# A change to a kernel

A Trainium2 kernel in Tile. Each change is traced through the code before it is run; then its result is given, and at the end why.

## The inputs

From the reference program:

~~~python
D_MODEL = 1024
BATCH = 1
SEQ = 256
DEPTH = 2
N_MEM = 256
D_MIX = D_MODEL
CONV_HEADS = 4
CONV_DIM = D_MIX // 4
CONV_WIDTH = 3
REC_HEADS = 4
REC_DIM = D_MIX // 2
REC_HEAD_DIM = REC_DIM // REC_HEADS
REC_EXPAND = 128
REC_FDIM = REC_HEADS * REC_EXPAND
CHUNK = 64
POOL_DIM = D_MIX - CONV_DIM - REC_DIM
POOL_WINDOWS = (2, 4, 8, 16)
POOL_GROUP = POOL_DIM // len(POOL_WINDOWS)
D_IN = 3 * CONV_DIM + 2 * REC_FDIM + 2 * REC_DIM + POOL_DIM
CA_HEADS = 4
CA_HEAD_DIM = D_MODEL // CA_HEADS
D_FF = 2816
ALPHA = (2.0 * DEPTH) ** 0.25
BETA = (8.0 * DEPTH) ** -0.25
LN_EPS = 1e-5
RMS_EPS = 1e-6
HEAD_DIM = 64
ROPE_THETA = 10000.0
EPS = 1e-6
Q_BLOCK = 128
A_HEADS = 4
MOBA_BLOCK = 256
MOBA_TOPK = 3
B_HEADS = 8
B_KV_HEADS = 2
WINDOW = 128
C_HEADS = 4
C_HALF = HEAD_DIM // 2
N_BRANCH = 3
CONV_W = 3
A_W = A_HEADS * HEAD_DIM
B_QW = B_HEADS * HEAD_DIM
B_KVW = B_KV_HEADS * HEAD_DIM
C_W = C_HEADS * HEAD_DIM
IN_COLS = sum(IN_SIZES)
_drawn_inputs = setup_inputs
def setup_inputs(seed=0):
    out = dict(first_inputs(seed))
    for name, value in second_inputs(seed + 1).items():
        if name != "x":
            out[name + "_2"] = value
    return out
def setup_inputs(seed=0):
    import zlib
    import numpy as np
    out = dict(_drawn_inputs(seed))
    spreads = {}
    factors = {'rec_norm_g': 8.0,
     'pool_scale': 8.0,
     'attn_norm_2': 2.759,
     'qn_a_2': 8.0,
     'kn_a_2': 8.0,
     'qn_b_2': 8.0,
     'kn_b_2': 8.0,
     'sinks_2': 5.985,
     'qn_c_2': 6.21,
     'kn_c_2': 5.924,
     'lam_k1_2': 6.246,
     'subln_2': 4.83,
     'mlp_norm_2': 3.692,
     'conv_b_2': 6.39}
    for name, (base, spread) in spreads.items():
        noise = np.random.default_rng([zlib.crc32(name.encode()), seed]).standard_normal(out[name].shape)
        drawn = base * np.exp(spread * noise) if base else spread * noise
        out[name] = __import__('jax').numpy.asarray(drawn.astype(out[name].dtype))
    for name, factor in factors.items():
        out[name] = (out[name] * factor).astype(out[name].dtype)
    return out
~~~

## The kernel

This version passes the check below. Parts that the changes do not touch are left out, as marked.

~~~python
from contextlib import ExitStack
import numpy as np
import concourse.bass as bass
import concourse.tile as tile
from concourse import mybir
from concourse.masks import make_identity
F32 = mybir.dt.float32
F32R = mybir.dt.float32r
U8 = mybir.dt.uint8
AF = mybir.ActivationFunctionType
OP = mybir.AluOpType
AX = mybir.AxisListType
PSUM = bass.MemoryType.PSUM
D = 1024
DEPTH = 2
DFF = 2816
NC_FF = DFF // 256
# ... lines 18 to 24 left out
def _slabs(w, kts=None):
    k, n = w.shape
    kts = list(range(k // 128)) if kts is None else list(kts)
    t = w.reshape(k // 128, 128, n // 512, 512)[kts]
    t = t.reshape(len(kts) // 2, 2, 128, n // 512, 512).transpose(3, 0, 2, 1, 4)
    return t.reshape(-1, 128, 1024)
# ... lines 31 to 39 left out
def _ffn_slabs(gate, up, down, depth):
    k = gate.shape[0]
    both = np.concatenate([gate.reshape(k, NC_FF, 1, 256), up.reshape(k, NC_FF, 1, 256)], axis=2)
    g = _slabs(both.reshape(k, NC_FF * 512)).reshape(NC_FF, 4, 128, 1024)
    d = down.reshape(NC_FF, 2, 128, 1024)
    return np.concatenate([(g if kind == "G" else d)[c] for kind, c in _ffn_order(depth)], axis=0)
def _qb_perm():
    cols = []
    for j in range(4):
        for h in (j, 4 + j):
            cols.extend(range(64 * h, 64 * h + 64))
    return np.array(cols)
# ... lines 52 to 54 left out
def _pack(i):
    f = np.float32
    a = {}
    w = []
    for l in range(DEPTH):
# ... lines 60 to 68 stand in the diff
    r = np.arange
    for l in range(DEPTH):
        wi = i["w_in_2"][l]
        comp = r(256).reshape(4, 2, 32).transpose(1, 0, 2).reshape(-1)
        head = np.concatenate([r(0, 512), r(512, 768), r(1280, 1536), qb, 1536 + comp, 1792 + comp])
        w.append(_slabs(wi[:, head]))
        w.append(_slabs256(wi[:, 2048:2304]))
        w.append(_slabs(wi[:, 2304:5376]))
        wp = np.concatenate([i["w_pb_2"][l][_qb_perm()], i["w_pa_2"][l], i["w_pc_2"][l]], axis=0)
        w.append(_slabs(wp))
        w.append(_slabs(i["w_out_2"][l]))
        w.append(_ffn_slabs(i["w_up_2"][l][:, :DFF], i["w_up_2"][l][:, DFF:], i["w_down_2"][l], MLP_DEPTH))
    a["w_stream"] = np.concatenate(w, axis=0)
    a["x"] = i["x"].reshape(2, 128, D)
    a["mem"] = i["mem"].reshape(2, 128, D)
    a["ln_gb"] = np.stack([i["ln_g"].reshape(DEPTH * 4, D), i["ln_b"].reshape(DEPTH * 4, D)], axis=1)
    def cols(v):
        return np.swapaxes(v.reshape(DEPTH, -1, 128), 1, 2)
    cw = i["conv_w"].reshape(DEPTH, 3, 2, 128).transpose(0, 3, 2, 1).reshape(DEPTH, 128, 6)
    a["cols1"] = np.concatenate([cw, cols(i["pool_scale"]), cols(i["rec_norm_g"])], axis=2)
    a["rec_lb"] = i["rec_lb"].reshape(DEPTH, 4, 128).transpose(2, 0, 1)
# ... lines 90 to 96 left out
    cv = np.concatenate([i["conv_w_2"], i["conv_b_2"][:, None, :]], axis=1)
    cv = cv.reshape(DEPTH, 4, 2, NC_FF, 2, 128).transpose(0, 5, 3, 2, 4, 1)
# ... lines 99 to 108 left out
    band = np.zeros((128, 4, 160), f)
# ... lines 110 to 138 left out
class Chain:
    def __init__(self, kern, gen):
        self.k, self.gen, self.ready, self.done = kern, gen, kern.t, False
    def step(self):
        k = self.k
        outer, k.mark = k.mark, k.t
        try:
            d = next(self.gen)
        except StopIteration:
            d, self.done = None, True
        if d is None or self.done:
# ... lines 150 to 154 left out
        else:
            self.ready = max(k.t, k.when[d.tensor.name])
# ... lines 157 to 160 left out
class Engine:
    def __init__(self, kern, key, eng):
        self.k, self.key, self.eng = kern, key, eng
    def __getattr__(self, name):
# ... lines 165 to 170 stand in the diff
        return call
class Engines:
    def __init__(self, kern, nc):
        self.tensor = Engine(kern, "pe", nc.tensor)
        self.scalar = Engine(kern, "act", nc.scalar)
        self.vector = Engine(kern, "dve", nc.vector)
        self.gpsimd = Engine(kern, "pool", nc.gpsimd)
        self.sync = Engine(kern, "sp", nc.sync)
# ... lines 179 to 185 stand in the diff
        self.tc, self.ins, self.out = tc, ins, out
        self.raw_nc = tc.nc
        self.nc = Engines(self, tc.nc)
        self.debug = debug
        self.nblocks = nblocks
        self.small = ctx.enter_context(tc.tile_pool(name="small", bufs=1))
        self.big = ctx.enter_context(tc.tile_pool(name="big", bufs=self.SLOTS))
        self.mid = ctx.enter_context(tc.tile_pool(name="mid", bufs=12))
        self.banks = ctx.enter_context(tc.tile_pool(name="banks", bufs=8, space=PSUM))
        ctx.enter_context(tc.manual_schedule())
        self.mark = 0.0
        self.free = dict.fromkeys(("pe", "act", "dve", "pool", "sp", "dma"), 0.0)
        self.when = {}
        self.read = {}
        self.by = {}
        self.psum = set()
# ... lines 202 to 205 left out
        self.nload = 0
        self.nprep = 0
        self.live = 0
        self.ring = 12
        self.nblk = 0
        self.used = 0
        self.half = ([], [])
# ... lines 213 to 218 stand in the diff
        return self.mid.tile([128, 512], dtype, tag="m", name=name)
    def tiny(self, shape, name, bufs=2, dtype=F32, tag=None):
        return self.small.tile(shape, dtype, tag=tag or name, name=name, bufs=bufs)
    def bank(self, name):
        t = self.banks.tile([128, 512], F32, tag="p", name=name)
        self.psum.add(t.tensor.name)
        return t
    @property
    def t(self):
        return self.free["pe"]
# ... lines 229 to 234 stand in the diff
        if name == "dma_start":
            start = max(self.free["dma"], self.t, self.when.get(names[1], 0.0))
            size = 4e-6 * float(np.prod(aps[0].shape))
            self.free["dma"] = start + size / 0.33
            end = start + 2.0 + size / 0.33
            self.when[names[0]] = end
            return
        for n in names:
            if self.by.get(n) != key:
                start = max(start, self.when.get(n, 0.0))
        start = max(start, self.read.get(names[0], 0.0))
# ... lines 246 to 261 left out
        self.free[key] = end
        for n in names[1:]:
            self.read[n] = max(end, self.read.get(n, 0.0))
        end += self.LATENCY[key]
# ... lines 266 to 273 stand in the diff
            self.nload += 1
    def prep_one(self):
        nc = self.nc
        n = self.nprep
        self.load_more()
        hi, lo = self.b4("wh", F32R), self.b4("wl", F32R)
        raw = self.raw.pop(n)
        for e in ("act", "dve"):
            self.free[e] = max(self.free[e], self.t - 1.0)
        mark = self.mark
        nc.scalar.activation(hi, raw, AF.Copy)
        nc.vector.tensor_tensor(lo, raw, hi.bitcast(F32), OP.subtract)
        self.mark = mark
        self.blk[n] = (hi, lo)
        self.nprep += 1
        self.live += 1
        self.load_more()
    def prep_more(self):
        while self.nprep < self.nblocks and self.live < self.ring:
            spare = self.nprep - self.used
            if spare >= 5 and self.free["dve"] > self.t + 0.3:
                break
            self.prep_one()
    def take(self, k):
        b = list(range(self.nblk, self.nblk + k))
        self.nblk += k
        return b
    def spawn(self, gen):
        c = Chain(self, gen)
        self.chains.append(c)
        return c
# ... lines 305 to 316 left out
    def idle(self, until=None):
# ... lines 318 to 320 left out
        assert nxt, ("nothing left to wait for", self.pos, self.live, self.ring, self.nprep, self.nblocks)
# ... lines 322 to 352 left out
    def phase(self, a, b, free=False):
        assert len(a) == len(b)
        end = len(self.half[0]) + len(a)
        if free:
            end += 99
        self.ends.extend([end] * len(a))
        self.half[0].extend(a)
        self.half[1].extend(b)
# ... lines 361 to 407 left out
    def linear(self, xf, nchunk, blocks, done, deps=None):
        segs = []
        for c in range(nchunk):
            cell = {}
            def out(cell=cell):
                if "p" not in cell:
                    cell["p"] = self.bank("lin")
                return cell["p"]
            for s in range(2):
                units = [(blocks[4 * c + k // 2], 512 * (k % 2), 512, lambda k=k: xf(k), out, k == 0, k == 7)
                         for k in range(4 * s, 4 * s + 4)]
                post = (lambda c=c, cell=cell: done(c, cell.pop("p"))) if s else None
                segs.append(Seg(units, deps[s] if deps and c == 0 else None, post))
        return segs
    def transposes(self, src, n, k=None):
# ... lines 423 to 426 left out
    def split(self, xt, j0, ps, n):
        nc = self.nc
        xh = xt[:, 0, j0:j0 + n, :].rearrange("p a b -> p (a b)")
        xl = xt[:, 1, j0:j0 + n, :].rearrange("p a b -> p (a b)")
        nc.scalar.activation(xh, ps, AF.Copy)
        nc.vector.tensor_tensor(xl, ps, xh.bitcast(F32), OP.subtract)
    def split_scaled(self, xt, j0, ps, g, n):
# ... lines 434 to 437 left out
        xh = xt[:, 0, j0:j0 + n, :].rearrange("p a b -> p (a b)")
        xl = xt[:, 1, j0:j0 + n, :].rearrange("p a b -> p (a b)")
        nc.scalar.activation(xh, y, AF.Copy)
        nc.vector.tensor_tensor(xl, y, xh.bitcast(F32), OP.subtract)
    def new_xt(self, name):
        return [self.b4(name, F32R).rearrange("p (s k t) -> p s k t", s=2, k=4) for _ in range(2)]
    @staticmethod
    def xget(xt):
        return lambda k: (xt()[k // 4][:, 0, k % 4, :], xt()[k // 4][:, 1, k % 4, :])
    def rsqrt(self, v, n):
        self.nc.gpsimd.tensor_tensor(v, v, self.neghalf[:, :n], OP.pow)
    def to_xt(self, src, xt, q):
        tp = self.transposes(lambda j: src[:, 512 * q + 128 * j:512 * q + 128 * j + 128], 4)
# ... lines 451 to 461 stand in the diff
        nc.vector.memset(self.neghalf, -0.5)
        def const(key, shape, dtype=F32):
            t = sm.tile(shape, dtype, name=key)
# ... lines 465 to 502 stand in the diff
        nc.scalar.activation(t[:, 1:3], t[:, 1:3], AF.Exp)
        nc.vector.tensor_tensor(t[:, 3], t[:, 1], t[:, 2], OP.add)
        nc.vector.reciprocal(t[:, 3], t[:, 3])
        nc.vector.tensor_tensor(t[:, 1], t[:, 1], t[:, 3], OP.mult)
        nc.vector.tensor_tensor(t[:, 2], t[:, 2], t[:, 3], OP.mult)
        nc.vector.tensor_tensor(t[:, 4], t[:, 1], t[:, 2], OP.add)
        nc.vector.tensor_tensor(t[:, 4], t[:, 4], t[:, 1], OP.subtract)
        nc.vector.tensor_scalar(t[:, 5], t[:, 4], -1.0, 1.0, OP.mult, OP.add)
        self.lb, self.oml = t[:, 4], t[:, 5]
    def load_gb(self, idx):
# ... lines 513 to 519 stand in the diff
        nc = self.nc
        g, b = gb
        h = self.h[hf]
        r = self.b4("h")
        c = self.b4("lnc")
        v = self.tiny([128, 8], "lnv")
        s1, nm, sq, ve = v[:, 0:2], v[:, 2:3], v[:, 3:5], v[:, 5:6]
        sl = [slice(512 * j, 512 * j + 512) for j in range(2)]
        for j, s in enumerate(sl):
            nc.vector.scalar_tensor_tensor(r[:, s], h[:, s], ALPHA * scale, banks[j], OP.mult, OP.add,
                                           accum_out=s1[:, j:j + 1])
        nc.vector.tensor_scalar(nm, s1[:, 0:1], s1[:, 1:2], -1.0 / D, OP.add, OP.mult)
        for j, s in enumerate(sl):
            nc.scalar.activation(c[:, s], r[:, s], AF.Square, bias=nm, accum_out=sq[:, j:j + 1])
        for j, s in enumerate(sl):
            nc.vector.scalar_tensor_tensor(r[:, s], r[:, s], nm, g[:, s], OP.add, OP.mult)
        nc.vector.tensor_scalar(ve, sq[:, 0:1], sq[:, 1:2], 1.0 / D, OP.add, OP.mult)
        nc.vector.tensor_scalar(ve, ve, 1e-5 * scale * scale, None, OP.add)
# ... lines 538 to 546 left out
    def feed(self, hf, src, m, cols=None):
        nc = self.nc
        xt = self.xt[hf] = self.new_xt("x")
# ... lines 550 to 555 left out
        def rest():
            yield m[1]
            out(1)
            if cols is not None:
                rs = self.rs[hf] = self.tiny([128, 1], "rs", 4)
# ... lines 561 to 565 left out
        self.next[hf][1] = self.spawn(rest())
    def then(self, hf, gen):
        self.next[hf] = [None, None]
        self.next[hf][0] = self.spawn(gen)
# ... lines 570 to 580 left out
    def ffn_phase(self, hidden, finish, depth):
# ... lines 582 to 587 left out
        for hf in range(2):
# ... lines 589 to 596 left out
            for kind, c in order:
                bl = blocks[kind, c]
# ... lines 599 to 642 left out
    def ffn(self, idx, cols=None):
# ... lines 644 to 647 left out
    def mixer(self, l):
# ... lines 649 to 654 left out
            def f(c, ps):
                if c == 0:
                    zfq[hf] = self.b4("zfq")
                    nc.scalar.activation(zfq[hf][:, :512], ps, AF.Sigmoid)
                elif c == 1:
                    nc.scalar.activation(zfq[hf][:, 512:], ps, AF.Copy)
                    chains["s", hf] = self.spawn(self.scores(hf, l, zfq[hf]))
                elif c == 2:
                    vg[hf] = self.b4("vg")
                    nc.scalar.activation(vg[hf][:, :512], ps, AF.Copy)
                elif c == 3:
                    nc.scalar.activation(vg[hf][:, 512:], ps, AF.Sigmoid)
                    chains["r", hf] = self.spawn(self.recur(hf, l, chains, vg))
                elif c == 4:
                    zc[hf] = self.b4("zc")
                    nc.scalar.activation(zc[hf][:, :512], ps, AF.Copy)
                else:
                    nc.vector.tensor_tensor(zc[hf][:, 512:768], zc[hf][:, 256:512], ps[:, 0:256], OP.mult)
                    nc.scalar.activation(zc[hf][:, 768:1024], ps[:, 256:512], AF.Copy)
                    chains["c", hf] = self.spawn(self.conv_pool(hf, l, zc))
            return f
        bl = self.take(24)
# ... lines 677 to 681 left out
        bl = self.take(8)
        banks = [[], []]
        def done_out(hf):
            def f(c, ps):
                banks[hf].append(ps)
                if c == 1:
                    self.then(hf, self.layer_norm(hf, banks[hf], 1.0, gb))
# ... lines 689 to 701 left out
    def scores(self, hf, l, zfq):
# ... lines 703 to 729 left out
        ps = self.bank("lev")
        product(ps)
        nc.vector.tensor_tensor(qk[:, :512], qk[:, :512], ft[:, :512], OP.mult)
        at = At(self.mark)
# ... lines 734 to 736 left out
        while m <= 64:
# ... lines 738 to 759 left out
            else:
                for b in range(nb):
                    s0, t0 = 2 * m * b, 2 * m * b + m
# ... lines 763 to 773 left out
    def recur(self, hf, l, chains, vg):
        nc = self.nc
        yield from self.wait(chains, [("s", hf)])
# ... lines 777 to 779 left out
        ps = self.bank("o")
# ... lines 781 to 785 left out
        on = self.b4("on")
# ... lines 787 to 799 left out
    def conv_pool(self, hf, l, zcs):
# ... lines 801 to 807 left out
        src = [zc[:, 512:640], zc[:, 640:768], zc[:, 0:128], zc[:, 128:256]]
# ... lines 809 to 825 left out
        ps = self.bank("pool")
# ... lines 827 to 840 left out
        ps = self.bank("pool2")
# ... lines 842 to 847 left out
    def mem_kv(self, l):
        nc = self.nc
        mt = [None, None]
        tok = []
        for mh in range(2):
            mm = self.b4("mem")
            nc.gpsimd.dma_start(mm, self.ins["mem"][mh])
# ... lines 855 to 858 left out
        def mem_in(mh):
            mt[mh] = self.new_xt("memt")
            yield tok[mh]
            for q in range(2):
                self.to_xt(tok[mh], mt[mh], q)
        mc = [self.spawn(mem_in(mh)) for mh in range(2)]
        def k_chain(mh, c, kt):
            yield kt
            tp = self.transposes(lambda j: kt[:, 128 * j:128 * j + 128], 4)
            if self.kT[c] is None:
                self.kT[c] = self.b4("kT").rearrange("p (a s) -> p a s", a=4)
            nc.scalar.activation(self.kT[c][:, :, 128 * mh:128 * mh + 128],
                                 tp.rearrange("p (a s) -> p a s", a=4), AF.Copy)
        def done_k(mh):
            def f(c, ps):
                kt = self.b4("ktok")
# ... lines 875 to 892 stand in the diff
        self.ot = [None, None]
        ch = {}
        kch = self.kch
        def attend(hf, c, qt):
# ... lines 897 to 901 left out
            while not all(k in kch and kch[k].done and kch[k].ready <= self.t for k in ((0, c), (1, c))):
# ... lines 903 to 909 left out
            mx = self.tiny([128, 6], "camx")
            nc.vector.tensor_reduce(mx[:, 0:2], ps.rearrange("p (e s) -> p e s", e=2), axis=AX.X, op=OP.max)
            nc.vector.tensor_scalar(mx[:, 2:4], mx[:, 0:2], -1.0 / 16, None, OP.mult)
            p = self.b4("cap")
            for e in range(2):
                s = slice(256 * e, 256 * e + 256)
                nc.scalar.activation(p[:, s], ps[:, s], AF.Exp, bias=mx[:, 2 + e:3 + e], scale=1.0 / 16,
                                     accum_out=mx[:, 4 + e:5 + e])
            nc.vector.reciprocal(mx[:, 4:6], mx[:, 4:6])
            for e in range(2):
                s = slice(256 * e, 256 * e + 256)
                nc.vector.tensor_scalar(p[:, s], p[:, s], mx[:, 4 + e:5 + e], None, OP.mult)
            yield None
            tp = self.transposes(lambda j: p[:, 128 * j:128 * j + 128], 4)
# ... lines 924 to 929 stand in the diff
                    j = 2 * e + d
                    for s in range(2):
# ... lines 932 to 935 left out
            if self.ot[hf] is None:
                self.ot[hf] = self.new_xt("ot")
            self.split(self.ot[hf][c], 0, ps, 4)
        def done_q(hf):
            def f(c, ps):
                qt = self.b4("qt")
                nc.scalar.activation(qt[:, :512], ps, AF.Copy)
                ch[hf, c] = self.spawn(attend(hf, c, qt))
            return f
# ... lines 945 to 950 stand in the diff
        banks = [[], []]
        def done_o(hf):
            def f(c, ps):
                banks[hf].append(ps)
                if c == 1:
                    self.then(hf, self.layer_norm(hf, banks[hf], 1.0, gb))
            return f
        self.phase(*[self.linear(self.xget(lambda hf=hf: self.ot[hf]), 2, bl, done_o(hf),
                                 [lambda hf=hf, c=c: [ch.get((hf, c))] for c in range(2)]) for hf in range(2)])
        yield True
    def consts2(self):
        nc, ins = self.nc, self.ins
        self.amask = self.const("amask", [128, 256])
        self.rope = []
        for hf in range(2):
            t = self.tiny([128, 192], f"rope{hf}", 2, tag="sh4")
            nc.gpsimd.dma_start(t, ins["rope"][hf])
            self.rope.append(t)
        self.cols2 = []
        for l in range(DEPTH):
            t = self.small.tile([128, 17], F32, name=f"cols2{l}")
            nc.gpsimd.dma_start(t, ins["cols2"][l])
            self.cols2.append(t)
    def consts2_layer(self, l):
        nc, ins = self.nc, self.ins
# ... lines 976 to 978 left out
        src = ins["rows2"]
        nc.gpsimd.dma_start(rows, bass.AP(tensor=src.tensor, offset=src.offset + l * 776, ap=[[0, 128], [1, 776]]))
# ... lines 981 to 984 left out
        for hf in range(2):
# ... lines 986 to 994 left out
        self.sinks = rows[:, o:o + 8]
        lt = self.tiny([128, 2, 32], "lamt", bufs=1)
# ... lines 997 to 999 left out
        ls = self.tiny([128, 3], "lams", bufs=1)
        nc.vector.tensor_reduce(ls[:, 0:2], lt, axis=AX.X, op=OP.add)
        nc.scalar.activation(ls[:, 0:2], ls[:, 0:2], AF.Exp)
        nc.vector.tensor_tensor(ls[:, 2:3], ls[:, 1:2], ls[:, 0:1], OP.subtract)
        nc.vector.tensor_scalar(ls[:, 2:3], ls[:, 2:3], LAM_INIT[l], None, OP.subtract)
        self.neglam = ls[:, 2:3]
# ... lines 1006 to 1023 stand in the diff
        nc = self.nc
        n = nh * w
        tmp = self.b4("rt")
        sq, t = tmp[:, :n], tmp[:, 512:512 + n]
        ss = self.tiny([128, 16], "hss")
        nc.scalar.activation(sq, ps, AF.Square, scale=self.rs[hf])
        nc.vector.tensor_reduce(ss[:, :nh], sq.rearrange("p (h d) -> p h d", h=nh), axis=AX.X, op=OP.add)
        nc.vector.tensor_scalar(ss[:, :nh], ss[:, :nh], 1.0 / w, 1e-6, OP.mult, OP.add)
        self.rsqrt(ss[:, :nh], nh)
        yield None
        nc.vector.tensor_scalar(ss[:, :nh], ss[:, :nh], self.rs[hf], None, OP.mult)
# ... lines 1035 to 1037 left out
        for (h0, h1, tb) in tabs:
# ... lines 1039 to 1044 left out
            nc.vector.tensor_tensor(sw[:, :, hw:], tt[:, :, :hw], sb[:, :, hw:], OP.mult)
            nc.vector.tensor_tensor(oo, oo, sw, OP.add)
    def mixer2(self, l):
# ... lines 1048 to 1053 stand in the diff
        def tab(kind, hf, qk):
            return self.tab[kind, hf][:, :, qk, :]
# ... lines 1056 to 1062 stand in the diff
            if tl not in self.qk2[hf]:
                self.qk2[hf][tl] = self.b4("qkT")
            dst = self.qk2[hf][tl][:, o0:o0 + n]
            nc.scalar.activation(dst, tp[:, :n], AF.Copy)
# ... lines 1067 to 1072 stand in the diff
                    self.v2[hf] = self.b4("v2")
                    nc.scalar.activation(self.v2[hf][:, 0:256], ps[:, 0:256], AF.Copy, scale=self.rs[hf])
                    nc.scalar.activation(self.v2[hf][:, 256:384], ps[:, 384:512], AF.Copy, scale=self.rs[hf])
                    ch["kb", hf] = self.spawn(qk_chain(hf, ps[:, 256:384], 2, 64, [(0, 2, tab("b", hf, 1))], "kb"))
                    ch["a", hf] = self.spawn(self.attn_a(hf, ch))
                elif c == 2:
                    ch["qb", hf] = self.spawn(qk_chain(hf, ps, 8, 64, [(0, 8, tab("b", hf, 0))], "qb"))
                    ch["b", hf] = self.spawn(self.attn_b(hf, ch))
                elif c == 3:
                    ch["qc", hf] = self.spawn(qk_chain(hf, ps, 16, 32, [(0, 8, tab("c", hf, 0)), (8, 16, tab("c", hf, 1))], "c"))
                elif c == 4:
                    nc.scalar.activation(self.v2[hf][:, 384:640], ps[:, 0:256], AF.Copy, scale=self.rs[hf])
                    ch["c", hf] = self.spawn(self.attn_c(hf, ch))
                else:
# ... lines 1087 to 1093 stand in the diff
        b3 = self.take(24)
        both = []
        for hf in range(2):
            xf = self.xget(lambda hf=hf: self.xt[hf])
            d = done(hf)
            segs = self.linear(xf, 4, b1, d, self.on_x(hf))
# ... lines 1100 to 1107 left out
            segs += self.linear(xf, 6, b3, lambda c, ps, d=d: d(c + 5, ps))
            both.append(segs)
        self.phase(*both)
        yield True
        wb = self.take(8)
# ... lines 1113 to 1123 stand in the diff
            yf = self.xget(lambda hf=hf: self.yt[hf])
            for n in range(2):
                cell = {}
                def out(br, cell=cell):
                    if br not in cell:
                        cell[br] = self.bank("br")
                    return cell[br]
                def part(brs, n=n, hf=hf, cell=cell):
                    g = self.gate[hf]
                    s = slice(512 * n, 512 * n + 512)
                    if self.mg[hf] is None:
                        self.mg[hf] = self.b4("mg")
                    mg = self.mg[hf]
# ... lines 1137 to 1148 stand in the diff
                    return (wb[4 * n + k // 2], 512 * (k % 2), 512, lambda k=k: yf(k),
                            lambda br=br: out(br), k == k0, k == k1)
                segs.append(Seg([mk(k, 1, 0, 3) for k in range(4)], lambda deps=deps: deps("b"), lambda part=part: part((1,))))
# ... lines 1152 to 1154 left out
        self.phase(*both)
        yield True
        bl = self.take(8)
        banks = [[], []]
        def done_out(hf):
# ... lines 1160 to 1169 stand in the diff
            self.yt[hf] = self.new_xt("yt")
        return self.yt[hf]
    def wait(self, ch, keys):
        while not all(k in ch and ch[k].done and ch[k].ready <= self.t for k in keys):
            yield 0.3
# ... lines 1175 to 1180 stand in the diff
                nc.tensor.matmul(ps[:, nk * i + 128 * kh:nk * i + 128 * kh + 128],
                                 q[r0:r0 + nr, qc:qc + 128], k[kh][r0:r0 + nr, kc:kc + 128],
                                 start=True, stop=True)
        n = len(heads)
        p3 = ps[:, :n * nk].rearrange("p (h s) -> p h s", h=n)
        own = p3[:, :, 128 * hf:128 * hf + 128]
        nc.vector.tensor_tensor(own, own, self.amask[:, 0:128][:, None, :].to_broadcast([128, n, 128]), OP.add)
        if window and hf:
            pv = p3[:, :, 0:128]
            nc.vector.tensor_tensor(pv, pv, self.amask[:, 128:256][:, None, :].to_broadcast([128, n, 128]), OP.add)
        return p3
    def pv(self, hf, p3, n, w, vcol):
        nc = self.nc
        nk = hf + 1
        tiles = [(i, kh) for i in range(n) for kh in range(nk)]
        pT = self.b4("pT")
        for g in range(0, len(tiles), 4):
            grp = tiles[g:g + 4]
            tp = self.transposes(lambda j: p3[:, grp[j][0], 128 * grp[j][1]:128 * grp[j][1] + 128], len(grp))
            nc.scalar.activation(pT[:, 128 * g:128 * (g + len(grp))], tp[:, :128 * len(grp)], AF.Copy)
        yield None
        ps = self.bank("pvo")
        for x, (i, kh) in enumerate(tiles):
            nc.tensor.matmul(ps[:, w * i:w * i + w], pT[:, 128 * x:128 * x + 128],
                             self.v2[kh][:, vcol(i):vcol(i) + w], start=(kh == 0), stop=(kh == nk - 1))
        self.po = ps
    def y_out(self, hf, on, kt0, n, g=None):
# ... lines 1208 to 1210 left out
        if g is None:
            self.split(yt[kt0 // 4], kt0 % 4, tp[:, 0:128 * n], n)
        else:
            self.split_scaled(yt[kt0 // 4], kt0 % 4, tp[:, 0:128 * n], g, n)
    def softmax_group(self, p3, n, nk, scale, sink=None, norm=True):
# ... lines 1216 to 1222 stand in the diff
            nc.vector.tensor_scalar(nm, m, -scale, None, OP.mult)
        else:
            nc.vector.scalar_tensor_tensor(m, m, scale, sink, OP.mult, OP.max)
# ... lines 1226 to 1234 stand in the diff
        return pv, sm
    def head_out(self, on, po, slots, sm):
        n, st = len(slots), slots[1] - slots[0] if len(slots) > 1 else 1
        o = on.rearrange("p (h d) -> p h d", d=64)[:, slots[0]:slots[-1] + 1:st]
        self.nc.vector.tensor_tensor(o, po[:, :64 * n].rearrange("p (h d) -> p h d", h=n),
                                     sm[:, :, None].to_broadcast([128, n, 64]), OP.mult)
    def attn_a(self, hf, ch):
        yield from self.wait(ch, [("qa", 0), ("qa", hf)])
        nk = 128 * (hf + 1)
        q = self.qk2[hf][0]
# ... lines 1245 to 1252 stand in the diff
        yield from self.y_out(hf, on, 4, 2)
    def attn_b(self, hf, ch):
        yield from self.wait(ch, [("kb", 0), ("kb", hf), ("qb", hf)])
        nk = 128 * (hf + 1)
        q = self.qk2[hf][0][:, 512:]
        ks = [self.qk2[j][1][:, 512:640] for j in range(hf + 1)]
        on = self.k2("bon")
# ... lines 1260 to 1267 stand in the diff
        yield from self.y_out(hf, on, 0, 4)
    def attn_c(self, hf, ch):
        nc = self.nc
        yield from self.wait(ch, [("qc", 0), ("qc", hf)])
        nk = 128 * (hf + 1)
        q = self.qk2[hf][1]
# ... lines 1274 to 1281 stand in the diff
            yield None
            yield from self.pv(hf, pv, 1, 64, lambda i: 384 + 64 * h)
# ... lines 1284 to 1286 left out
        ss = self.tiny([128, 4], "css")
        nc.vector.tensor_tensor(sq, v, v, OP.mult)
        nc.vector.tensor_reduce(ss, sq, axis=AX.X, op=OP.add)
        nc.vector.tensor_scalar(ss, ss, 1.0 / 64, 1e-6, OP.mult, OP.add)
        self.rsqrt(ss, 4)
        nc.vector.tensor_tensor(v, v, ss[:, :, None].to_broadcast([128, 4, 64]), OP.mult)
        yield from self.y_out(hf, on, 6, 2, self.subg)
    def mlp(self, l, last):
        nc = self.nc
        edge = {}
        cv = self.conv2.rearrange("p (c j k) -> p c j k", c=NC_FF, j=4)
        def hidden(hf, ps, hts, c):
            u = self.b4("u")
            nc.scalar.activation(u[:, :512], ps, AF.Copy, scale=self.rs[hf])
            yield u
            while hf == 1 and c not in edge:
# ... lines 1303 to 1313 left out
            if hf == 0:
                e = self.tiny([128, 4, 2], "edge", bufs=6)
                nc.vector.tensor_copy(e, t4[:, :, 126:128])
                edge[c] = e
            else:
                e = edge.pop(c)
                x = self.tiny([128, 4, 3], "edgx", bufs=2)
                nc.vector.tensor_tensor(x[:, :, 0:2], e, w[:, :, 0:1].to_broadcast([128, 4, 2]), OP.mult)
                nc.vector.tensor_tensor(x[:, :, 2], e[:, :, 1], w[:, :, 1], OP.mult)
                nc.vector.tensor_tensor(y[:, :, 0:2], y[:, :, 0:2], x[:, :, 0:2], OP.add)
                nc.vector.tensor_tensor(y[:, :, 0], y[:, :, 0], x[:, :, 2], OP.add)
            yield None
            s = self.k2("ms")[:, 0:256].rearrange("p (j t) -> p j t", j=2)
            nc.scalar.activation(s, y[:, 0:2, :], AF.Silu)
# ... lines 1328 to 1332 left out
            hts.append(ht)
        def finish(hf, banks):
# ... lines 1335 to 1345 stand in the diff
    def program(self):
        for l in range(DEPTH):
            self.ring = 12
            yield from self.ffn(4 * l)
            self.ring = 11
            yield from self.mixer(l)
            yield from self.cross(l)
            self.ring = 12
            if l < DEPTH - 1:
                yield from self.ffn(4 * l + 3)
        self.consts2()
        self.consts2_layer(0)
        yield from self.ffn(4 * DEPTH - 1, self.cols2[0][:, 0:8])
        for l in range(DEPTH):
            self.ring = 9
            yield from self.mixer2(l)
            self.ring = 12
            yield from self.mlp(l, l == DEPTH - 1)
            if l + 1 < DEPTH:
                self.consts2_layer(l + 1)
def _body(tc, ins, out, nblocks, debug=None):
    with ExitStack() as ctx:
        Kernel(ctx, tc, ins, out, nblocks, debug).build()
def kernel(**inputs):
# ... lines 1370 to 1373 left out
    ins = {k: nc.dram_tensor(f"in_{k}_dram", a.shape, mybir.dt.from_np(a.dtype), kind="ExternalInput").ap()
# ... lines 1375 to 1380 left out
~~~

## The check

Each version is built for the chip and then run in the instruction-level simulator with its race detector on. The run must end, and the outputs must be finite and agree with the reference within bounds. A version can fail by a data race, a semaphore race, a deadlock, NaN or inf, wrong values, a read of memory that it has not written, or a refusal by the build. The simulator fills memory that was never written with NaN and refuses most reads of bytes that still belong to an earlier tile. Tile gives a tile its slot at its first write; tiles of one tag take their slots in the order in which the code first writes them, while other ready work may be reordered; a deadlock over slots is found when the kernel is built.

## Change 1, to the kernel above

~~~diff
--- before.py
+++ after.py
@@ -60,9 +60,11 @@
         w.append(_ffn_slabs(i["ffn1_gate"][l], i["ffn1_up"][l], i["ffn1_down"][l], FFN_DEPTH))
         w.append(_slabs(i["w_in"][l][:, _IN1_COLS]))
         w.append(_slabs(i["ca_k"][l]))
-        w.append(_slabs(i["ca_v"][l]))
+        cv = _slabs(i["ca_v"][l])
+        w.append(cv[:4])
         w.append(_slabs(i["w_out"][l], MIX_ORDER))
         w.append(_slabs(i["ca_q"][l]))
+        w.append(cv[4:])
         w.append(_slabs(i["ca_o"][l]))
         w.append(_ffn_slabs(i["ffn2_gate"][l], i["ffn2_up"][l], i["ffn2_down"][l], FFN_DEPTH))
     qb = 768 + _qb_perm()
@@ -165,6 +167,8 @@
         fn = getattr(self.eng, name)
         def call(*args, **kw):
             r = fn(*args, **kw)
+            if name == "activation":
+                self.k.tables(args[2])
             self.k.issued(self.key, name, [a for a in list(args) + list(kw.values()) if hasattr(a, "tensor")],
                           kw.get("accum_out") is not None)
             return r
@@ -179,7 +183,8 @@
 class Kernel:
     LAG = 3
     RAW = 4
-    SLACK = 0.6
+    SLACK = 0.3
+    HOLDS = 5
     SLOTS = 42
     LATENCY = {"pe": 0.25, "act": 0.25, "dve": 0.2, "pool": 0.25}
     def __init__(self, ctx, tc, ins, out, nblocks, debug=None):
@@ -213,6 +218,8 @@
         self.pos = [0, 0]
         self.ends = []
         self.todo = None
+        self.holds = 0
+        self.table = 0
     def b4(self, name, dtype=F32):
         return self.big.tile([128, 1024], dtype, tag="b", name=name)
     def k2(self, name, dtype=F32):
@@ -229,6 +236,11 @@
     @t.setter
     def t(self, v):
         self.free["pe"] = v
+    def tables(self, func):
+        table = {AF.Exp: 0, AF.Tanh: 0, AF.Sigmoid: 1, AF.Silu: 2}.get(func, self.table)
+        if table != self.table:
+            self.free["act"] += 1.28
+            self.table = table
     def issued(self, key, name, aps, accum):
         names = [a.tensor.name for a in aps]
         start = self.free[key]
@@ -266,8 +278,8 @@
         self.when[names[0]] = max(end, self.when.get(names[0], 0.0))
         self.by[names[0]] = key
         self.mark = max(self.mark, end)
-    def load_more(self):
-        while self.nload < min(self.nblocks, self.nprep + self.RAW):
+    def load_more(self, most=None):
+        while self.nload < min(self.nblocks, most or self.nprep + self.RAW):
             n = self.nload
             self.raw[n] = self.b4("raw")
             self.nc.sync.dma_start(self.raw[n], self.ins["w_stream"][n])
@@ -451,11 +463,11 @@
         self.split(xt[q], 0, tp, 4)
     def setup(self):
         nc, ins, sm = self.nc, self.ins, self.small
-        self.h = [None, None]
+        self.h = [self.b4("h") for _ in range(2)]
         self.xt = [None, None]
-        for hf in range(2):
-            self.h[hf] = self.b4("h")
-            nc.scalar.dma_start(self.h[hf], ins["x"][hf])
+        nc.sync.dma_start(self.h[0], ins["x"][0])
+        self.load_more(2)
+        nc.sync.dma_start(self.h[1], ins["x"][1])
         self.ident = sm.tile([128, 128], F32, name="ident")
         make_identity(nc, self.ident)
         self.neghalf = sm.tile([128, 16], F32, name="neghalf")
@@ -465,38 +477,41 @@
             nc.gpsimd.dma_start(t, ins[key])
             return t
         self.const = const
-        def x_in(hf):
-            yield self.h[hf]
-            self.xt[hf] = self.new_xt("x")
-            for q in range(2):
-                self.to_xt(self.h[hf], self.xt[hf], q)
         self.next = {}
         self.rs = [None, None]
         for hf in range(2):
-            c = self.spawn(x_in(hf))
-            self.next[hf] = [c, c]
+            self.xt[hf] = self.new_xt("x")
+            self.t = max(self.t, self.when[self.h[hf].tensor.name])
+            cs = []
+            for q in range(2):
+                self.to_xt(self.h[hf], self.xt[hf], q)
+                cs.append(self.spawn(iter(())))
+                self.prep_one()
+            self.next[hf] = cs
     def consts1(self):
         ins = self.ins
+        yield 20.0
         lv = self.b4("lv")
-        self.nc.gpsimd.dma_start(lv[:, :768], ins["levels"])
-        self.levels = self.tiny([128, 768], "levels", 1, U8, tag="sh5")
-        self.nc.vector.tensor_copy(self.levels, lv[:, :768])
+        self.nc.sync.dma_start(lv[:, :768], ins["levels"])
         band = self.tiny([128, 640], "band", 1, tag="sh1")
-        self.nc.gpsimd.dma_start(band, ins["band"])
+        self.nc.sync.dma_start(band, ins["band"])
         self.band = band.rearrange("p (g t) -> p g t", g=4)
         self.cols1 = []
         self.wpool = []
         for l in range(DEPTH):
             c = self.small.tile([128, 12], F32, name=f"cols1{l}")
-            self.nc.gpsimd.dma_start(c, ins["cols1"][l])
+            self.nc.sync.dma_start(c, ins["cols1"][l])
             self.cols1.append(c)
         rl = self.small.tile([128, DEPTH, 4], F32, name="reclb")
-        self.nc.gpsimd.dma_start(rl, ins["rec_lb"])
-        self.rl = rl
-    def lower_bound(self):
+        self.nc.sync.dma_start(rl, ins["rec_lb"])
+        yield rl
+        self.levels = self.tiny([128, 768], "levels", 1, U8, tag="sh5")
+        self.nc.vector.tensor_copy(self.levels, lv[:, :768])
+        self.lower_bound(rl)
+    def lower_bound(self, rl):
         nc = self.nc
         t = self.small.tile([128, 6, 4], F32, name="lbt")
-        a0, a1 = self.rl[:, 0, :], self.rl[:, 1, :]
+        a0, a1 = rl[:, 0, :], rl[:, 1, :]
         nc.vector.tensor_tensor(t[:, 0], a0, a1, OP.max)
         nc.vector.tensor_tensor(t[:, 1], a0, t[:, 0], OP.subtract)
         nc.vector.tensor_tensor(t[:, 2], a1, t[:, 0], OP.subtract)
@@ -513,7 +528,7 @@
         g, b = self.b4("lng"), self.b4("lnb")
         src = self.ins["ln_gb"]
         for t, j in ((g, 0), (b, 1)):
-            self.nc.gpsimd.dma_start(t, bass.AP(tensor=src.tensor, offset=src.offset + (2 * idx + j) * D,
+            self.nc.sync.dma_start(t, bass.AP(tensor=src.tensor, offset=src.offset + (2 * idx + j) * D,
                                                 ap=[[0, 128], [1, D]]))
         return g, b
     def layer_norm(self, hf, banks, scale, gb, cols=None):
@@ -875,18 +890,23 @@
                 nc.scalar.activation(kt[:, :512], ps, AF.Copy)
                 kch[mh, c] = self.spawn(k_chain(mh, c, kt))
             return f
-        def done_v(mh):
-            def f(c, ps):
+        def done_v(mh, c):
+            def f(_, ps):
                 if c == 0:
                     self.v[mh] = self.b4("v")
                 nc.scalar.activation(self.v[mh][:, 512 * c:512 * c + 512], ps, AF.Copy)
+                self.vch.add((mh, c))
             return f
         bl = self.take(8)
         self.phase(*[self.linear(self.xget(lambda mh=mh: mt[mh]), 2, bl, done_k(mh),
                                  [lambda mh=mh: [mc[mh]]] * 2) for mh in range(2)])
         yield True
-        bl = self.take(8)
-        self.phase(*[self.linear(self.xget(lambda mh=mh: mt[mh]), 2, bl, done_v(mh)) for mh in range(2)])
+        self.vch = set()
+        def more_v(c):
+            bl = self.take(4)
+            self.phase(*[self.linear(self.xget(lambda mh=mh: mt[mh]), 1, bl, done_v(mh, c)) for mh in range(2)])
+        self.more_v = more_v
+        more_v(0)
         yield True
     def cross(self, l):
         nc = self.nc
@@ -924,6 +944,8 @@
             pT = p[:, 512:]
             nc.scalar.activation(pT, tp, AF.Copy)
             yield None
+            while not {(0, c), (1, c)} <= self.vch:
+                yield 0.3
             ps = self.bank("po")
             for e in range(2):
                 for d in range(2):
@@ -945,6 +967,8 @@
         bl = self.take(8)
         self.phase(*[self.linear(self.xget(lambda hf=hf: self.xt[hf]), 2, bl, done_q(hf),
                                  self.on_x(hf)) for hf in range(2)])
+        yield True
+        self.more_v(1)
         yield True
         gb = self.load_gb(4 * l + 2)
         bl = self.take(8)
@@ -1006,18 +1030,22 @@
         sg = self.tiny([128, 1], "sublng", bufs=1)
         nc.vector.tensor_scalar(sg, self.cols2[l][:, 16:17], 1.0 - LAM_INIT[l], None, OP.mult)
         self.subg = sg
-    def residual(self, hf, banks, cols):
+    def residual(self, hf, banks, cols, scale=None):
         nc = self.nc
         x = self.h[hf]
         m = []
         for j in range(2):
             s = slice(512 * j, 512 * j + 512)
-            nc.vector.tensor_tensor(x[:, s], x[:, s], banks[j], OP.add)
+            if scale is None:
+                nc.vector.tensor_tensor(x[:, s], x[:, s], banks[j], OP.add)
+            else:
+                nc.vector.scalar_tensor_tensor(x[:, s], banks[j], scale, x[:, s], OP.mult, OP.add)
             m.append(At(self.mark))
+            if cols is None:
+                nc.sync.dma_start(self.out[128 * hf:128 * hf + 128, s], x[:, s])
         if self.debug is not None:
             self.debug(self, hf, x)
         if cols is None:
-            nc.sync.dma_start(self.out[128 * hf:128 * hf + 128, :], x)
             return
         yield from self.feed(hf, x, m, cols)
     def head_norm_rope(self, hf, ps, nh, w, tabs, out):
@@ -1048,6 +1076,7 @@
         nc = self.nc
         self.qk2 = [{}, {}]
         self.v2 = [None, None]
+        self.hrs = [None, None]
         self.gate = [[None] * 3 for _ in range(2)]
         self.yt = [None, None]
         ch = {}
@@ -1056,7 +1085,9 @@
         def qk_chain(hf, ps, nh, w, tabs, key, kb=False):
             o = self.b4("qkr")
             n = nh * w
+            self.holds += 1
             yield from self.head_norm_rope(hf, ps, nh, w, tabs, o[:, :n])
+            self.holds -= 1
             yield None
             tp = self.transposes(lambda j: o[:, 128 * j:128 * j + 128], n // 128)
             tl, o0 = {"a": (0, 0), "qb": (0, 512), "c": (1, 0), "kb": (1, 512)}[key]
@@ -1067,6 +1098,9 @@
             self.qk2[hf][key] = dst
         def done(hf):
             def f(c, ps):
+                if c == 5:
+                    self.hrs[hf] = self.tiny([128, 1], "hrs", 4)
+                    nc.vector.tensor_scalar(self.hrs[hf], self.rs[hf], 0.5, None, OP.mult)
                 if c == 0:
                     ch["qa", hf] = self.spawn(qk_chain(hf, ps, 8, 64, [(0, 4, tab("a", hf, 0)), (4, 8, tab("a", hf, 1))], "a"))
                 elif c == 1:
@@ -1087,7 +1121,7 @@
                     g, half = divmod(c - 5, 2)
                     if half == 0:
                         self.gate[hf][g] = self.b4("gate")
-                    nc.scalar.activation(self.gate[hf][g][:, 512 * half:512 * half + 512], ps, AF.Sigmoid, scale=self.rs[hf])
+                    nc.scalar.activation(self.gate[hf][g][:, 512 * half:512 * half + 512], ps, AF.Tanh, scale=self.hrs[hf])
             return f
         b1 = self.take(16)
         b2 = self.take(2)
@@ -1113,11 +1147,11 @@
         self.mg = [None, None]
         mch = {}
         self.mt2 = [None, None]
-        def merge_chain(hf):
+        def merge_chain(hf, q):
             yield self.mg[hf]
-            self.mt2[hf] = self.new_xt("mt2")
-            for q in range(2):
-                self.to_xt(self.mg[hf], self.mt2[hf], q)
+            if self.mt2[hf] is None:
+                self.mt2[hf] = self.new_xt("mt2")
+            self.to_xt(self.mg[hf], self.mt2[hf], q)
         both = []
         for hf in range(2):
             segs = []
@@ -1137,12 +1171,12 @@
                     for br in brs:
                         ps = cell.pop(br)
                         if br == 1:
-                            nc.vector.tensor_tensor(mg[:, s], ps, g[1][:, s], OP.mult)
+                            nc.vector.scalar_tensor_tensor(mg[:, s], g[1][:, s], 1.0, ps, OP.add, OP.mult)
                         else:
-                            nc.vector.tensor_tensor(g[br][:, s], ps, g[br][:, s], OP.mult)
+                            nc.vector.scalar_tensor_tensor(g[br][:, s], g[br][:, s], 1.0, ps, OP.add, OP.mult)
                             nc.vector.tensor_tensor(mg[:, s], mg[:, s], g[br][:, s], OP.add)
-                    if 2 in brs and n == 1:
-                        mch[hf] = self.spawn(merge_chain(hf))
+                    if 2 in brs:
+                        mch[hf, n] = self.spawn(merge_chain(hf, n))
                 def deps(br, hf=hf):
                     return [ch.get((b, hf)) for b in br]
                 def mk(k, br, k0, k1, n=n, yf=yf, out=out):
@@ -1160,10 +1194,10 @@
             def f(c, ps):
                 banks[hf].append(ps)
                 if c == 1:
-                    self.then(hf, self.residual(hf, banks[hf], self.cols2[l][:, 8:16]))
+                    self.then(hf, self.residual(hf, banks[hf], self.cols2[l][:, 8:16], 0.5))
             return f
         self.phase(*[self.linear(self.xget(lambda hf=hf: self.mt2[hf]), 2, bl, done_out(hf),
-                                 [lambda hf=hf: [mch.get(hf)]] * 2) for hf in range(2)])
+                                 [lambda hf=hf, q=q: [mch.get((hf, q))] for q in range(2)]) for hf in range(2)])
         yield True
     def new_yt(self, hf):
         if self.yt[hf] is None:
@@ -1175,6 +1209,9 @@
     def group_scores(self, hf, heads, q, k, window):
         nc = self.nc
         nk = 128 * (hf + 1)
+        while self.holds >= self.HOLDS:
+            yield 0.3
+        self.holds += 1
         ps = self.bank("as")
         for i, (r0, nr, qc, kc) in enumerate(heads):
             for kh in range(hf + 1):
@@ -1216,7 +1253,7 @@
         nc = self.nc
         p = self.b4("pe")
         pv = p[:, :n * nk].rearrange("p (h s) -> p h s", h=n)
-        mx = self.tiny([128, 24], "amx", bufs=4)
+        mx = self.tiny([128, 24], "amx", bufs=8)
         m, nm, sm, sk = mx[:, 0:n], mx[:, 4:4 + n], mx[:, 8:8 + n], mx[:, 12:12 + n]
         nc.vector.tensor_reduce(m, p3, axis=AX.X, op=OP.max)
         if sink is None:
@@ -1226,9 +1263,12 @@
             nc.vector.tensor_scalar(nm, m, -1.0, None, OP.mult)
             nc.vector.tensor_tensor(sk, sink, m, OP.subtract)
             nc.scalar.activation(sk, sk, AF.Exp)
+        yield None
         for i in range(n):
             nc.scalar.activation(pv[:, i, :], p3[:, i, :], AF.Exp, bias=nm[:, i:i + 1], scale=scale,
                                  accum_out=sm[:, i:i + 1])
+        self.holds -= 1
+        yield None
         if sink is not None:
             nc.vector.tensor_tensor(sm, sm, sk, OP.add)
         nc.vector.reciprocal(sm, sm)
@@ -1245,8 +1285,8 @@
         ks = [self.qk2[j][0] for j in range(hf + 1)]
         on = self.k2("aon")[:, 0:256]
         for b in range(2):
-            p3 = self.group_scores(hf, [(64 * b, 64, 128 * t, 256 + 128 * t) for t in range(2)], q, ks, False)
-            pv, sm = self.softmax_group(p3, 2, nk, 0.125)
+            p3 = yield from self.group_scores(hf, [(64 * b, 64, 128 * t, 256 + 128 * t) for t in range(2)], q, ks, False)
+            pv, sm = yield from self.softmax_group(p3, 2, nk, 0.125)
             yield None
             yield from self.pv(hf, pv, 2, 64, lambda i: 64 * (2 * i + b))
             self.head_out(on, self.po, [b, 2 + b], sm)
@@ -1260,8 +1300,8 @@
         n = 4 if hf == 0 else 2
         for t0 in range(0, 4, n):
             for b in range(2):
-                p3 = self.group_scores(hf, [(64 * b, 64, 128 * t, 0) for t in range(t0, t0 + n)], q, ks, True)
-                pv, sm = self.softmax_group(p3, n, nk, 0.125, self.sinks[:, 4 * b + t0:4 * b + t0 + n])
+                p3 = yield from self.group_scores(hf, [(64 * b, 64, 128 * t, 0) for t in range(t0, t0 + n)], q, ks, True)
+                pv, sm = yield from self.softmax_group(p3, n, nk, 0.125, self.sinks[:, 4 * b + t0:4 * b + t0 + n])
                 yield None
                 yield from self.pv(hf, pv, n, 64, lambda i: 256 + 64 * b)
                 self.head_out(on, self.po, [2 * t + b for t in range(t0, t0 + n)], sm)
@@ -1274,8 +1314,8 @@
         ks = [self.qk2[j][1] for j in range(hf + 1)]
         on = self.k2("con")[:, 0:256]
         for h in range(4):
-            p3 = self.group_scores(hf, [(32 * h, 32, 128 * t, 256 + 128 * t) for t in range(2)], q, ks, False)
-            pv, sm = self.softmax_group(p3, 2, nk, 32 ** -0.5)
+            p3 = yield from self.group_scores(hf, [(32 * h, 32, 128 * t, 256 + 128 * t) for t in range(2)], q, ks, False)
+            pv, sm = yield from self.softmax_group(p3, 2, nk, 32 ** -0.5)
             nc.vector.tensor_scalar(sm[:, 1:2], sm[:, 1:2], self.neglam, None, OP.mult)
             nc.vector.tensor_scalar(pv[:, 0, :], pv[:, 0, :], sm[:, 0:1], None, OP.mult)
             nc.vector.scalar_tensor_tensor(pv[:, 0, :], pv[:, 1, :], sm[:, 1:2], pv[:, 0, :], OP.mult, OP.add)
@@ -1335,11 +1375,8 @@
             self.then(hf, self.residual(hf, banks, None if last else self.cols2[l + 1][:, 0:8]))
         yield from self.ffn_phase(hidden, finish, MLP_DEPTH)
     def build(self):
-        self.load_more()
         self.setup()
-        self.prep_more()
-        self.consts1()
-        self.lower_bound()
+        self.spawn(self.consts1())
         self.main(self.program())
         for hf in range(2):
             self.finish(self.next[hf][0])
~~~

### Trace

1. Hunks, in order.
- `_pack`: `ca_v` slabs split, `cv[:4]` before `w_out`, `cv[4:]` after `ca_q`.
- `Engine.call`, `tables`: cost model; `SLACK`: 0.6 to 0.3. `holds`, `HOLDS = 5`: Python counter for tag "p".
- `load_more(most)`; `setup`: `x` loads move to `nc.sync`, `to_xt` and four `prep_one` run inline.
- `consts1`: becomes a chain, loads on `nc.sync`; `lower_bound(rl)`.
- `load_gb`: broadcast load from `nc.gpsimd` to `nc.sync`.
- `mem_kv`, `cross`: V projection in two phases of `take(4)`; set `vch`.
- `residual`: optional `scale`; output stored in halves.
- `mixer2`: `hrs`, gate as `Tanh`, `scalar_tensor_tensor` merge, `merge_chain(hf, q)`, residual scale 0.5.
- `group_scores`, `softmax_group`: generators; "amx" `bufs` 4 to 8; callers use `yield from`.
- `build`: `load_more`, `prep_more`, `lower_bound` calls removed.

2. Weight order. `_slabs` of a [1024, 1024] weight gives `t` of shape [4, 2, 128, 2, 512], transposed `(3, 0, 2, 1, 4)`: the column chunk is outermost. Slabs 0 to 3 hold columns 0:512, slabs 4 to 7 columns 512:1024. Is the `take` order the stream order? Stream: `ca_k` 8, `cv[:4]`, `w_out` 8, `ca_q` 8, `cv[4:]`, `ca_o` 8. Code: `take(8)` for K, `more_v(0)` `take(4)`, mixer `take(8)`, cross `take(8)` for q, `self.more_v(1)` `take(4)`, `take(8)` for o. The call of `mem_kv` is left out; the old stream put K and V between `w_in` and `w_out`, and the new stream keeps K and `cv[:4]` in that place. The total is still 8 slabs, so `nblocks` holds.

3. `linear(..., 1, bl, done_v(mh, c))`: c inside is 0, so blocks `bl[k // 2]` for k = 0 to 7 are `bl[0..3]`, with start at k = 0 and stop at k = 7. The outer c picks `self.v[mh][:, 0:512]` or `[:, 512:1024]`. The tile is allocated at c = 0 only, and both halves get a writer.

4. Does `attend` read V before it is written? `while not {(0, c), (1, c)} <= self.vch` precedes the "po" bank, and `self.vch.add((mh, c))` follows the activation that writes the half. Group c covers q columns 512c onward, two heads of 256, so it needs V columns 512c:512c+512; the index line of the matmul is left out. Layer 1 resets `self.vch = set()` in its own `mem_kv`. Can the loop spin for ever? The `more_v(1)` segments have no deps and precede the o phase, whose deps are `ch.get((hf, c))`. If half 0 blocks on `attend(0, 1)` while `(1, 1)` is missing, half 1 must advance; the K condition `((0, c), (1, c))` has the same form, but the scheduler lines are left out.

5. Banks and slots in `cross`. During the new loop `attend` has traced all readers of its score bank and of `tp`, so it holds no bank, only `p`. `mt[0]`, `mt[1]` (4 "b" tiles) now live through `w_out` and `ca_q`. Count at the V phase: h 2, xt 4, mt 4, kT 2, v 2, ring 11 × 2 = 22, raw 4 gives 40; `qt`, `cap` and `ot` come on top, against `SLOTS = 42`. The xt tiles die with the q phase and `live` is often under the ring. In the old code the same 22 + 4 + h, xt, kT, v = 36 stood beside four `qt` and `cap` pairs, so peaks are not simultaneous as this sum assumes. The exact peak depends on left-out scheduler lines; a slot deadlock is possible, and the printed lines do not establish one.

6. `setup`. `load_more(2)` loads blocks 0 and 1. The first `prep_one` calls `load_more()` up to `nprep + RAW` = 4 and pops `raw[0]`; the next three pop 1, 2, 3, each loaded earlier. `self.b4("h")` for both halves is called first, while `h[1]` is written after two raw tiles; slots go by first write, so the order is h0, raw0, raw1, h1. `self.when[...]` is filled by `issued` for `dma_start`. `iter(())` ends at the first `next`, giving `done`. `make_identity` is traced above the loop that calls `to_xt`.

7. `consts1` as a chain. `self.band`, `self.cols1`, `self.levels`, `self.lb` are set after modelled time 20 plus one DMA. Their readers `scores`, `recur`, `conv_pool` come after the whole first `ffn`, 11 × 6 = 66 blocks of matmuls. A float yield already exists (`yield 0.3`), and `yield rl` finds `when` set by its DMA. The Trainium skill's page "DMA: Bandwidth & Descriptors" ties casting DMAs to GpSimd. The moved loads write F32 tiles; `levels` lands in F32 `lv` and is cast to U8 by `tensor_copy`; `band` is built with `f`. None casts. The `load_gb` source repeats with step 0 over 128 partitions, which that page allows for a source.

8. Gate arithmetic. sigmoid(z) = (1 + tanh(z/2)) / 2. `hrs = rs * 0.5` gives `tanh(z/2)`; `(g + 1.0) * ps` is twice the old product, for branch 1 and for branches 0 and 2. So `mg` is doubled, the `w_out_2` product is linear, and `banks[j] * 0.5 + x` restores it. `hrs[hf]` is written at `c == 5`, above the first gate activation in the same call; c = 6 to 10 reuse it. `[128, 1]` F32 as `scale` matches the form of `rs`.

9. New VectorE operands. The Trainium skill's page "PSUM — Partial Sum Buffer" allows one tensor input from PSUM. In the merge, `g` is SBUF and `ps` PSUM; in `residual`, `banks[j]` is PSUM and `x` SBUF. Each has exactly one, all at partition 0.

10. `merge_chain(hf, q)`. It is spawned when branch 2 of n = q has been added, so `mg[:, 512q:512q+512]` is final; `to_xt` reads only those columns and writes `mt2[hf][q]`. In `linear`, `deps[s]` guards k = 4s to 4s+3, which `xget` maps to `xt[k // 4]` = tile s. Deps and tiles line up.

11. `holds`. Each `group_scores` increments once and is followed directly by a `softmax_group` that decrements after its last Exp; `qk_chain` pairs its own. The test and the increment have no yield between them. Score banks are taken only at `holds` ≤ 4; `qk_chain` may add unguarded, for instance 5 + 1, leaving 2 of 8 banks for "lin" and transposes. A holder needs no further bank before its decrement in the printed lines, and the counter always falls, since only a `yield None` and no waiting loop stands between increment and decrement. Six attention chains exist (a, b, c × 2 halves), each with one "amx" tile live up to `head_out`; 6 ≤ 8 slots. `self.po` is set and read by `head_out` with no yield between.

12. Output. j = 0, 1 store columns 0:512 and 512:1024 of rows `128 * hf` onward, each after the add of that slice. The regions are disjoint and cover the tensor; the generator returns without yielding, as before.

13. Weighing. Stream order, indices, algebra and operand spaces agree, and no certain fault is found. The possible faults are a slot deadlock on tag "b" or "p" (steps 5, 11), then a scheduler stall (step 4). The riskiest new access is the read of `self.v[..][:, 512:1024]` in `attend`, closed by `while not {(0, c), (1, c)} <= self.vch`. The version is expected to pass.

Verdict before the run: it passes the check (chance of passing: 70 in 100).

### Result

The version passed the check.

## Why change 1 passed

A near version deadlocked:

~~~text
DeadlockException: Deadlock detected!
Tile amx_10800 (needed by I-10801, InstTensorReduce from kernel.py::169) is waiting for a slot of tag 'amx' (without tag= or offset=, a tile's tag is its name) of pool 'small' (bufs=4); all of that tag's slots are held by amx_10511, amx_10553, amx_10647, amx_10683.
If the tiles on a line above must be live at the same time, raise bufs= for their tag or give some of them another tag.
  line 1405, in kernel: with tile.TileContext(nc) as tc:
~~~

From that version to this one (the hunks that bear on the fault; 7 others are left out):

~~~diff
--- before.py
+++ after.py
@@ -182,6 +184,6 @@
     LAG = 3
     RAW = 4
-    SLACK = 0.6
-    HOLDS = 3
+    SLACK = 0.3
+    HOLDS = 5
     SLOTS = 42
     LATENCY = {"pe": 0.25, "act": 0.25, "dve": 0.2, "pool": 0.25}
@@ -1245,5 +1254,5 @@
         p = self.b4("pe")
         pv = p[:, :n * nk].rearrange("p (h s) -> p h s", h=n)
-        mx = self.tiny([128, 24], "amx", bufs=4)
+        mx = self.tiny([128, 24], "amx", bufs=8)
         m, nm, sm, sk = mx[:, 0:n], mx[:, 4:4 + n], mx[:, 8:8 + n], mx[:, 12:12 + n]
         nc.vector.tensor_reduce(m, p3, axis=AX.X, op=OP.max)
~~~

The weakest place is tag "amx" in `softmax_group`. `mx` takes its slot at `nc.vector.tensor_reduce(m, p3, ...)`. It stays live through the two new `yield None` lines, and in `attn_a` and `attn_b` also through `pv`, until `head_out` reads `sm` on VectorE. Other chains write their own `mx` meanwhile.

The rule comes from the message: tiles of one tag that must be live together need as many `bufs`. The count comes from the code: three attention chains in two halves, one `mx` each at a time, so at most 6. `bufs=8` covers that in any interleaving.

The near version had `bufs=4`. There `amx_10800`, needed by `I-10801` (an `InstTensorReduce`), waited while four tiles held all slots. Their last reads likely stood behind it on VectorE; the message does not name the chains. `HOLDS = 3` did not bound the count, because `self.holds -= 1` comes before the last reads of `sm`. That deadlock was found while building, so no program resulted.

The kernel before the change passed with `bufs=4`. Its `softmax_group` had no yield, so `attn_c` reached its printed reads of `sm` unbroken, and its tile was short-lived. That alone does not bound the count at 4: `attn_a` and `attn_b` in two halves can hold four tiles across their yields, and a tile of `attn_c` would be a fifth. The pass shows that this build did not block on the tag; the scheduler lines are left out. On a chip: not run.

The trace in hindsight. One detail is false and harmless: step 7 has `self.band` and `self.cols1` set after the DMA wait, but they are assigned above `yield rl`; only `self.levels` and `self.lb` follow it. Step 11 decided it with "6 ≤ 8 slots". Its "live up to `head_out`" rests on left-out lines for `attn_c`, whose printed reads of `sm` come before `pv`; the bound of 6 stands. Step 13 ranked tags "b" and "p" and the V read as the risks and omitted "amx", where the near version failed.

Steps 2, 4, 5 and 7 rested on left-out lines: the `mem_kv` call, the V index and scheduler, the slot peak, the dtype of `levels` and the time at which `consts1` resumes. The result settles the doubts of steps 4, 5 and 11 for this build: no stall and no slot deadlock on "b" or "p".

To carry over. When a change adds yields between the first write and the last read of a tagged tile in interleaved chains, count the chains that can hold that tag at once and compare the count with `bufs`. A counter that is decremented before the tile's last read does not bound it.
